# A change to a kernel

A Trainium2 kernel in raw Bass. Each change is traced through the code before it is run; then its result is given, and at the end why.

## The inputs

From the reference program:

~~~python
D_MODEL = 1024
BATCH = 1
SEQ = 512
DEPTH = 1
CHUNK = 64
N_HEADS = 8
HEAD_DIM = 64
D_ATTN = N_HEADS * HEAD_DIM
LEFT_CHUNKS = 8
BAND = (LEFT_CHUNKS + 1) * CHUNK
REL_CLIP = 128
N_REL = 2 * REL_CLIP + 1
D_CONV = D_MODEL // 2
CONV_W = 31
N_BRANCH = 2
D_IN = 2 * D_CONV + 3 * D_ATTN + N_BRANCH * D_MODEL
PEER_HEADS = 8
PEER_NKEYS = 128
PEER_N = PEER_NKEYS * PEER_NKEYS
PEER_DQ = 256
PEER_DH = PEER_DQ // 2
PEER_TOPK = 16
PEER_BLOCK = 128
EPS = 1e-6
NEG_INF = -1e30
kernel_name = 'hybrid_conv_chunkattn_peer_adaln'
_drawn_inputs = setup_inputs
def setup_inputs(seed: int = 0) -> dict:
    key = jax.random.key(seed)
    ks = jax.random.split(key, 24)
    f32 = jnp.float32
    def nrm(k, shape, scale):
        return jax.random.normal(k, shape, f32) * scale
    L, D = DEPTH, D_MODEL
    return {
        'x': nrm(ks[0], (BATCH, SEQ, D), 1.0),
        'c': nrm(ks[1], (BATCH, D), 1.0),
        'w_ada': nrm(ks[2], (L, D, 6 * D), 0.5 * D ** -0.5),
        'b_ada': nrm(ks[3], (L, 6 * D), 0.02),
        'norm1_g': 1.0 + nrm(ks[4], (L, D), 0.1),
        'norm2_g': 1.0 + nrm(ks[5], (L, D), 0.1),
        'w_in': nrm(ks[6], (L, D, D_IN), D ** -0.5),
        'conv_dw': nrm(ks[7], (L, CONV_W, D_CONV), CONV_W ** -0.5),
        'conv_b': nrm(ks[8], (L, D_CONV), 0.02),
        'conv_ln_g': 1.0 + nrm(ks[9], (L, D_CONV), 0.1),
        'conv_ln_b': nrm(ks[10], (L, D_CONV), 0.02),
        'w_conv_out': nrm(ks[11], (L, D_CONV, D), D_CONV ** -0.5),
        'q_norm_g': 1.0 + nrm(ks[12], (L, HEAD_DIM), 0.1),
        'k_norm_g': 1.0 + nrm(ks[13], (L, HEAD_DIM), 0.1),
        'rel_bias': nrm(ks[14], (L, N_HEADS, N_REL), 0.5),
        'w_attn_out': nrm(ks[15], (L, D_ATTN, D), D_ATTN ** -0.5),
        'w_out': nrm(ks[16], (L, D, D), D ** -0.5),
        'peer_wq': nrm(ks[17], (L, D, PEER_HEADS * PEER_DQ), D ** -0.5),
        'peer_keys': nrm(ks[18], (L, PEER_HEADS, 2, PEER_NKEYS, PEER_DH), PEER_DH ** -0.5),
        'peer_u': nrm(ks[19], (L, PEER_N, D), D ** -0.5),
        'peer_v': nrm(ks[20], (L, PEER_N, D), PEER_HEADS ** -0.5),
    }
def setup_inputs(seed=0):
    import zlib
    import numpy as np
    out = dict(_drawn_inputs(seed))
    spreads = {}
    factors = {'b_ada': 4.096,
     'norm1_g': 4.14,
     'norm2_g': 2.697,
     'conv_b': 8.0,
     'conv_ln_g': 4.216,
     'conv_ln_b': 23.077,
     'q_norm_g': 8.0,
     'k_norm_g': 8.0,
     'rel_bias': 4.995}
    for name, (base, spread) in spreads.items():
        noise = np.random.default_rng([zlib.crc32(name.encode()), seed]).standard_normal(out[name].shape)
        drawn = base * np.exp(spread * noise) if base else spread * noise
        out[name] = __import__('jax').numpy.asarray(drawn.astype(out[name].dtype))
    for name, factor in factors.items():
        out[name] = (out[name] * factor).astype(out[name].dtype)
    return out
~~~

## The kernel

This version passes the check below. Parts that the changes do not touch are left out, as marked.

~~~python
from contextlib import ExitStack
import numpy as np
import concourse.bass as bass
from concourse import mybir
ACT = mybir.ActivationFunctionType
ALU = mybir.AluOpType
AX = mybir.AxisListType
F32 = mybir.dt.float32
F32R = mybir.dt.float32r
U32 = mybir.dt.uint32
BF16 = mybir.dt.bfloat16
F16 = mybir.dt.float16
P = 128
T = 512
D = 1024
DC = D // P
TT = T // P
# ... lines 18 to 22 left out
CC = 4
# ... lines 24 to 35 left out
PAR_COLS = _at
GLU0, QK0, V0, MIX0 = 0, 8, 16, 20
# ... lines 38 to 93 left out
assert DOT_LAPS % 2 == 1
C_RING = 8
ADA = 6 * DC
# ... lines 97 to 103 stand in the diff
    return 2 * pair + r % 2, r // 2
def block_program(nc, w_front, w_sh, w_ada, c_d, par_d, const_d, selt_d, x_d, toep_d, keys_d, u_d, v_d, u_rows_d, g_d, a_d, x2_d, cond_d, out_d):
    ctx = ExitStack()
    with ctx:
        def sb(name, shape, dt=F32):
            return ctx.enter_context(nc.sbuf_tensor("sb_" + name, shape, dt))
        def sem(name):
            return ctx.enter_context(nc.semaphore(name))
        w_hi = sb("w_hi", [P, RING, 1024], F32R)
# ... lines 113 to 120 stand in the diff
        par = sb("par", [P, PAR_COLS])
        const = sb("const", [P, 5 * P])
        ones = sb("ones", [P, P])[:, :]
        htok = sb("htok", [P, D])
        selt = htok[0:16, :]
        mod = sb("mod", [P, ADA])
        small = sb("small", [P, 160])
        scr = sb("scr", [P, 13952])
# ... lines 129 to 135 left out
        def at(off, shape):
            n = int(np.prod(shape))
            v = scr[:, off:off + n]
            if len(shape) == 2:
                return v.rearrange("p (a b) -> p a b", b=shape[1])
            if len(shape) == 3:
                return v.rearrange("p (a b c) -> p a b c", b=shape[1], c=shape[2])
            return v
# ... lines 144 to 147 left out
        toep = at(6272, [2, T])
        toeps = [toep[:, 0, :], toep[:, 1, :], htok[:, 0:T], htok[:, T:2 * T]]
        r1 = 7296
        ada = at(r1, [4, 1024])
        ada2 = at(0, [2, 1024])
        cond2 = at(6272, [1024])
        pt = at(r1, [2, TT, T])
        gate = at(r1, [DC, T])
# ... lines 156 to 166 stand in the diff
        tmp = at(12928, [2, T])
        y_add, y_sq = tmp[:, 0, :], tmp[:, 1, :]
        scores = at(0, [TT, 2 * PH, NKEY])
        keys = at(8192, [2 * PH, NKEY])
        qf = at(10240, [2, T])
        wf = wide[:, :, :].rearrange("p a b -> p (a b)")
# ... lines 173 to 226 left out
        def lap_used(lap):
            if isinstance(lap, int) and lap >= DOT_LAPS:
                return EARLY_DOTS + DOT_LAPS * (2 * PICKS_LAP) + (lap - DOT_LAPS) * PICKS_LAP
# ... lines 230 to 236 stand in the diff
        par_in = sem("par_in")
        ones_ok = sem("ones_ok")
        x_in = [sem(f"x_in{i}") for i in range(2)]
        selt_in = sem("selt_in")
        sh_in = [sem(f"sh_in{i}") for i in range(DC)]
        condc_in = sem("condc_in")
# ... lines 243 to 255 stand in the diff
        keys_in = sem("keys_in")
        old_in = [sem(f"old_in{i}") for i in range(2)]
        new_in = [sem(f"new_in{i}") for i in range(2)]
# ... lines 259 to 262 left out
        w_round = sem("w_round")
        w_split = sem("w_split")
        w_used = sem("w_used")
        cond_ok = sem("cond_ok")
        cond_out = sem("cond_out")
        cond2_in = sem("cond2_in")
# ... lines 269 to 274 stand in the diff
        ms_ok = sem("ms_ok")
        rt_early = sem("rt_early")
        rt_ok = sem("rt_ok")
        a_pre = sem("a_pre")
        a_hi = sem("a_hi")
        a_lo = sem("a_lo")
# ... lines 281 to 335 left out
        t3_ok = sem("t3_ok")
        fin_ok = sem("fin_ok")
        def sums_read(n):
# ... lines 339 to 345 stand in the diff
                kind = MIX[n - MIX0]
                return (m_ok, kind[1] + 1) if kind[0] == "out" else (sig_ok, CC + 2 * kind[1] + kind[2] + 1)
# ... lines 348 to 350 left out
        def _(sp):
            for i in range(2):
                half = slice(i * DC // 2, (i + 1) * DC // 2)
                sp.dma_start(x[:, half, :], x_d[half].rearrange("c p t -> p c t")).then_inc(x_in[i], 16)
            def load(n, slot, src):
                if not isinstance(n, int) or n >= RING:
                    sp.wait_ge(w_split, n - RING + 1)
                return sp.dma_start(stage[:, slot, :], src.rearrange("a p n -> p (a n)"))
# ... lines 359 to 385 stand in the diff
                    load(turn * RING + slot, slot, w_front[bass.ds(turn * RING + slot, 1)]).then_inc(w_in[slot], 16)
            with sp.Fori(0, G_FIRST // RING) as turn:
                for slot in range(RING):
                    load(turn * RING + (FRONT + slot), slot, u_d[bass.ds(turn * RING + slot, 1)]).then_inc(w_in[slot], 16)
            def gate_write(part):
                sp.wait_ge(g_cp, (part + 1) * (TB // 4))
                sp.dma_start(g_d[:, :, part:part + 1, :].rearrange("a p n m -> p a (n m)"),
# ... lines 393 to 399 left out
            def tile_free(lap, first):
                if not first:
                    sp.wait_ge(c_mul, lap * (2 * LAP) - 2 * LAP)
            def old_g(lap, s, first=False):
                tile_free(lap, first)
                sp.dma_start(tiles[s][0], g_d[bass.ds(lap, 1)].rearrange("a p n m -> p (a n m)")).then_inc(old_in[s], 16)
# ... lines 406 to 409 left out
            def old_a(lap, s, first=False):
                tile_free(lap, first)
                for i in range(2):
                    sp.wait_ge(a_out[i], lap * (16 * LAP // 2) + 16 * LAP // 2)
                sp.dma_start(a_old[s], a_d[bass.ds(lap * LAP, LAP)].rearrange("a p t -> p a t")).then_inc(at_in[s], 16)
            def lap_loads(lap, s, first=False, last=False):
# ... lines 416 to 418 left out
                for k in range(LAP):
# ... lines 420 to 425 left out
                    if first and k == 0:
                        for i in range(2):
                            sp.wait_ge(gw_out[i], 16 * ND // TB // 2)
# ... lines 429 to 433 left out
                    if k == 1 and last:
                        sp.wait_ge(c_mul, 2 * LAP * (LAPS - 1))
                        sp.wait_ge(x2_out, 16)
                        sp.dma_start(xend, x2_d.rearrange("c p t -> p c t")).then_inc(x2_in, 16)
# ... lines 438 to 443 left out
            for m in range(DC):
                sp.wait_ge(fin_ok, m + 1)
                sp.dma_start(out_d[m], xend[:, m, :]).then_inc(out_in[m % 2], 16)
            for i in range(2):
                sp.wait_ge(out_in[i], 16 * DC // 2)
        @block.gpsimd
# ... lines 450 to 456 stand in the diff
                    pool.wait_ge(qkn_ok, DC)
                elif h >= 4:
                    pool.wait_ge(sb_ok, PAIR * (h // 2 - 1))
                pool.dma_start(toeps[h % 4], toep_d[:, h, :]).then_inc(toep_in[h % 2], 16)
                pool.wait_ge(toep_in[h % 2], 16 * (h // 2 + 1))
                nc.gpsimd.memset(toeps[h % 4][0:CHUNK, T - CHUNK:T], MASKED).then_inc(msk_ok, 1)
            pool.wait_ge(o_ok, HEADS * TT)
            pool.wait_ge(cond_out, 16)
            pool.dma_start(cond2, cond_d.to_broadcast([P, D])).then_inc(cond2_in, 16)
            for n in range(ADA_FIRST, ADA):
                if n >= ADA_FIRST + 2:
                    pool.wait_ge(ada_used, n - 1 - SH_ROW)
                pool.dma_start(ada2[:, n % 2, :], w_ada[n - SH_ROW]).then_inc(ada2_in[n % 2], 16)
            pool.wait_ge(m_ok, DC)
            pool.dma_start(keys[:, :, :], keys_d).then_inc(keys_in, 16)
            def split_unit(n, slot):
                pool.wait_ge(w_round, n + 1)
                if isinstance(n, int):
                    pool.wait_ge(w_split, n)
                else:
                    pool.nop(nofuse=True)
                nc.gpsimd.tensor_tensor(w_lo[:, slot, :], stage[:, slot, :], w_hi[:, slot, :].bitcast(F32),
                                        ALU.subtract).then_inc(w_split, 1)
# ... lines 480 to 511 left out
        def round_unit(act, n, slot):
            act.wait_ge(w_in[slot], 16 * (n // RING + 1) if isinstance(n, int) else n[1])
            nn = n if isinstance(n, int) else n[0]
            if not isinstance(n, int) or n >= RING:
                act.wait_ge(w_used, nn - RING + 1)
            nc.scalar.activation(w_hi[:, slot, :], stage[:, slot, :], ACT.Copy).then_inc(w_round, 1)
        @block.scalar
        def _(act):
            act.dma_start(cond_row, c_d).then_inc(condr_in, 16)
            act.dma_start(cond_col, c_d.rearrange("o (p k) -> (o p) k", k=DC)).then_inc(condc_in, 16)
            act.wait_ge(condc_in, 16)
            nc.scalar.activation(cond_col, cond_col, ACT.Silu).then_inc(condc_ok, 1)
            act.wait_ge(condb_ok, 2)
            for half in range(2):
                nc.scalar.activation(cond[:, half * 512:half * 512 + 512], UB[half][:, :], ACT.Silu).then_inc(cond_ok, 1)
            squares = 0
            def square(src, used):
                nonlocal squares
                if used > 0:
# ... lines 531 to 560 stand in the diff
                nc.scalar.activation(act_hi[:, m, :], wide[:, m, :], ACT.Copy).then_inc(a_hi, 1)
# ... lines 562 to 571 stand in the diff
                act.wait_ge(w_used, n + 1)
                if n < QK0:
# ... lines 574 to 578 left out
                elif n < V0:
                    nc.scalar.activation(wide[:, n - QK0, :], pb, ACT.Copy).then_inc(qk_ok, 1)
# ... lines 581 to 585 left out
            act.wait_ge(ms_ok, 2)
            nc.scalar.activation(rstd[0:16, :], rstd[0:16, :], ACT.Sqrt).then_inc(rt_ok, 1)
            act.wait_ge(cond_out, 16)
            for tt in range(TT):
# ... lines 590 to 593 left out
                nc.scalar.activation(vtok[:, tt, :], UB[tt][:, :], ACT.Copy).then_inc(v_ok, 1)
            for s in range(HEADS * TT + LAG + 1):
                if s < HEADS * TT:
                    act.wait_ge(sb_ok, s + 1)
                    nc.scalar.activation(sc(s), sc(s), ACT.Exp,
                                         bias=small[:, 120 + s % 8:121 + s % 8],
                                         accum_out=small[:, 128 + s % 8:129 + s % 8]).then_inc(e_ok, 1)
# ... lines 601 to 603 left out
                if 0 <= r < HEADS * TT:
# ... lines 605 to 609 left out
                    nc.scalar.activation(pt[:, h % 2, 0:q + 1, q * P:(q + 1) * P],
                                         UB[r % 2][:, 0:n].rearrange("p (b q) -> p b q", q=P),
                                         ACT.Copy).then_inc(pt_ok, 1)
# ... lines 613 to 618 left out
            nc.scalar.activation(mix_hi[:, CC + 3, :], UB[3][:, :], ACT.Copy).then_inc(a_hi, 1)
            hi += 1
            def mix_evac(n):
                kind = MIX[n - MIX0]
                if kind[0] == "gate":
                    _, m, br = kind
                    act.wait_ge(w_used, n + 1)
                    nc.scalar.activation(gate[:, m, :] if br else wide[:, m, :], UB[n % 4][:, :], ACT.Sigmoid).then_inc(sig_ok, 1)
            for n in range(MIX0, WOUT0):
                if n == Y_SQ:
                    act.wait_ge(ms_ok, 4)
                    nc.scalar.activation(rstd, rstd, ACT.Sqrt).then_inc(rt_ok, 1)
# ... lines 631 to 639 left out
                if n == Y_OUT - 2:
                    for i in range(CC):
                        act.wait_ge(y_nrm, i + 1)
                        nc.scalar.activation(y[:, i, :], y[:, i, :], ACT.Silu, scale=col("ln_g", i),
                                             bias=col("ln_b", i)).then_inc(y_act, 1)
                        act.wait_ge(y_act, i + 1)
                        nc.scalar.activation(mix_hi[:, i, :], y[:, i, :], ACT.Copy).then_inc(a_hi, 1)
                        hi += 1
            def merged_round(m):
# ... lines 649 to 652 left out
                nc.scalar.activation(act_hi[:, m, :], wide[:, m, :], ACT.Copy).then_inc(a_hi, 1)
                hi += 1
            for m in range(DC):
                merged_round(m)
            for n in range(WOUT0, WQ0):
# ... lines 658 to 669 stand in the diff
                    half = int(m == DC - 1)
                    act.wait_ge(ht_ok, 4 * half + 4)
                    nc.scalar.activation(htok[:, half * 512:half * 512 + 512], XB[half][:, :], ACT.Copy).then_inc(ht_cp, 1)
            def wq_evac(c):
# ... lines 674 to 677 left out
                nc.scalar.activation(qf[:, c % 2, :], UB[n % 4][:, :], ACT.Copy).then_inc(qf_ok, 1)
            def ks_evac(c):
                act.wait_ge(ks_ok, c + 1)
                nc.scalar.activation(scores[:, :, c, :], XB[c % 2][:, :].rearrange("p (t k) -> p t k", t=TT),
                                     ACT.Copy).then_inc(sc_ok, 1)
# ... lines 683 to 691 left out
            nc.scalar.activation(rank_of.rearrange("p (r c) -> p r c", c=P),
                                 iota16.rearrange("p (r o) -> p r o", o=1).to_broadcast([P, TOPK, P]),
                                 ACT.Copy).then_inc(ro_ok, 1)
# ... lines 695 to 787 left out
            for half in range(2):
                for tt in (0, 2):
                    act.wait_ge(o_sum, half * DT + tt + 1)
                    nc.scalar.activation(oend[:, tt, half * 512:half * 512 + 512], bank[half * DT + tt][:, :],
                                         ACT.Copy).then_inc(o_cp[tt], 1)
        @block.vector
        def _(dve):
# ... lines 795 to 803 left out
            def split_unit(n, slot):
                dve.wait_ge(w_round, n + 1)
                nc.vector.tensor_tensor(w_lo[:, slot, :], stage[:, slot, :], w_hi[:, slot, :].bitcast(F32),
                                        ALU.subtract).then_inc(w_split, 1)
            lo = 0
            def lo_part(dst, src, hi_ap):
                nonlocal lo
                dve.wait_ge(a_hi, lo + 1)
                nc.vector.tensor_tensor(dst, src, hi_ap.bitcast(F32), ALU.subtract).then_inc(a_lo, 1)
                lo += 1
            def ada_unit(n, src, by, arrived, value):
                dve.wait_ge(arrived, value)
                nc.vector.tensor_tensor_reduce(src, src, by, 1.0, 0.0, ALU.mult, ALU.add,
                                               mod[:, n:n + 1]).then_inc(ada_used, 1)
            def ada_rest(n):
                if n == ADA_FIRST:
                    dve.wait_ge(cond2_in, 16)
                ada_unit(n, ada2[:, n % 2, :], cond2, ada2_in[n % 2], 16 * ((n - ADA_FIRST) // 2 + 1))
            nc.vector.memset(ones, 1.0).then_inc(ones_ok, 1)
# ... lines 823 to 838 stand in the diff
            def norm_scale(width):
                count["ms"] = count.get("ms", 0) + 1
# ... lines 841 to 856 stand in the diff
                ada_first(DC + m)
                dve.wait_ge(ada_used, ADA_ORDER.index(DC + m) + 1)
                nc.vector.scalar_tensor_tensor(out=small[:, 8 + m:9 + m], in0=mod[:, DC + m:DC + m + 1],
                                               scalar=small[:, 48 + m:49 + m], in1=col("g1", m),
                                               op0=ALU.add, op1=ALU.mult).then_inc(mod_ok, 1)
            def shift_col(m):
# ... lines 863 to 891 stand in the diff
                    w, i = k2 // 2, 2 * pair + k2 % 2
                    src, wt = u[:, i, w:w + T], col("dw", i * TAPS + w)
                    if w == 0:
                        dve.wait_ge(u_ok, i + 1)
                        dve.wait_ge(msk_ok, 1)
                        ins = nc.vector.tensor_scalar(y[:, i, :], src, wt, col("conv_b", i), ALU.mult, ALU.add)
# ... lines 898 to 903 left out
            done = 0
            for n in range(MIX0):
                if QUAD - 2 <= n <= V0:
                    split_unit(n + 2, (n + 2) % RING)
                if n == V0:
                    done = conv(done, 7)
                    split_unit(n + 3, (n + 3) % RING)
                j = n - 1
                if 0 <= j < QK0 and j % 2 == 1:
                    i = j // 2
                    dve.wait_ge(w_used, j + 1)
                    dve.wait_ge(sig_ok, i + 1)
# ... lines 916 to 922 stand in the diff
                    dve.wait_ge(rt_ok, 2)
                    nc.vector.reciprocal(rstd[0:16, :], rstd[0:16, :]).then_inc(ms_ok, 1)
                if n > V0:
                    for m in range((n - V0 - 1) * 3, min((n - V0) * 3, 8)):
                        dve.wait_ge(rb_ok, m + 1)
                        dve.wait_ge(qk_ok, m + 1)
                        nc.vector.scalar_tensor_tensor(out=wide[:, m, :], in0=wide[:, m, :],
                                                       scalar=small[:, 40:41] if m < 4 else col("kg"),
                                                       in1=XB[m % 2][:, :], op0=ALU.mult, op1=ALU.mult
                                                       ).then_inc(qkn_ok, 1)
                        done = conv(done, (4, 3, 2, 3, 3, 2, 3, 2)[m])
                if 4 <= n <= V0:
                    done = conv(done, 6 if n < V0 else 5)
            def o_lo(pair):
                nonlocal lo
                dve.wait_ge(a_hi, lo + 1)
                nc.vector.tensor_tensor(mix_lo[:, CC + pair, :], UB[2 + pair % 2][:, :],
                                        mix_hi[:, CC + pair, :].bitcast(F32), ALU.subtract).then_inc(a_lo, 1)
                lo += 1
            for s in range(HEADS * TT + 4):
# ... lines 943 to 947 left out
                if s < HEADS * TT:
# ... lines 949 to 957 left out
                    nc.vector.tensor_scalar(small[:, 120 + s % 8:121 + s % 8], small[:, 112 + s % 8:113 + s % 8], -1.0,
                                            None, ALU.mult).then_inc(sb_ok, 1)
                if 0 <= r < HEADS * TT:
                    dve.wait_ge(ri_ok, r + 1)
                    nc.vector.tensor_scalar(sc(r), sc(r), small[:, 136 + r % 8:137 + r % 8],
                                            None, ALU.mult).then_inc(p_ok, 1)
                if s >= PAIR + 11 and (s - 11) % PAIR == 0:
                    o_lo((s - 11) // PAIR - 1)
            def merge(m):
                n = MIX0 + MIX.index(("out", m))
                dve.wait_ge(w_used, n + 1)
                dve.wait_ge(sig_ok, CC + 2 * m + 2)
# ... lines 970 to 972 left out
                nc.vector.tensor_tensor(wide[:, m, :], wide[:, m, :], gate[:, m, :], ALU.add).then_inc(m_ok, 1)
            split_unit(MIX0, MIX0 % RING)
            done = conv(done, 4)
# ... lines 976 to 979 left out
            for n in range(MIX0, Y_SUM):
                split_unit(n + 3, (n + 3) % RING)
                done = conv(done, 6)
# ... lines 983 to 985 left out
            dve.wait_ge(tap_ok, CC * TAPS)
            for i in range(1, CC):
                if i > 1:
                    dve.wait_ge(ys_ok, i - 1)
                nc.vector.tensor_tensor(y_add, y[:, 0, :] if i == 1 else y_add, y[:, i, :], ALU.add).then_inc(ys_ok, 1)
            dve.wait_ge(y_sum, 1)
            link(nc.vector.tensor_scalar(rstd, XB[0][:, :], 1.0 / 512, None, ALU.mult))
# ... lines 993 to 1004 stand in the diff
            for n in range(Y_SQ + 3, Y_OUT + 1):
                split_unit(n, n % RING)
# ... lines 1007 to 1009 left out
            for i in range(CC):
                lo_part(mix_lo[:, i, :], y[:, i, :], mix_hi[:, i, :])
            split_unit(Y_OUT + 1, (Y_OUT + 1) % RING)
# ... lines 1013 to 1027 left out
            dve.wait_ge(ada_used, n1 - SH_ROW)
# ... lines 1029 to 1032 left out
            for n in range(WOUT0, WQ0 + 1):
                if n < WQ0:
                    split_unit(n + 2, (n + 2) % RING)
                    ada_rest(ADA_FIRST + n - MIX0)
                m = n - 1 - WOUT0
                if m >= 0:
                    dve.wait_ge(w_used, n)
                    nc.vector.scalar_tensor_tensor(out=x[:, m, :], in0=UB[(n - 1) % 4][:, :],
# ... lines 1041 to 1051 stand in the diff
                    normal(m)
                if m >= 2:
                    lo_part(act_lo[:, m - 2, :], wide[:, m - 2, :], act_hi[:, m - 2, :])
            def first_level(tt, h):
                if h == 0 and tt == 0:
                    dve.wait_ge(a_lo, lo)
# ... lines 1058 to 1109 left out
            def indices(tt, piece):
# ... lines 1111 to 1140 left out
                if part < 2 and rest == 3:
                    if tt >= 1 and part == 0:
                        dve.wait_ge(ijt_ok, tt)
                    sums = eights[:, part, :, :].rearrange("p r k -> p (r k)")
# ... lines 1145 to 1191 left out
            def hot_batch(it, n, first):
# ... lines 1193 to 1196 left out
                parts = bw[:, it % 2, n, :, :].rearrange("p m (a o b) -> p (m a) o b", o=1, b=2)
# ... lines 1198 to 1256 left out
            def lap_ops(j, off, dots=True, last=False):
# ... lines 1258 to 1262 left out
                def add(k):
                    n = 4 * (k // 2) + 2 + k % 2 if dots else k
                    before = n - 1 if k % 2 or not dots else n - 3
                    if isinstance(lap, int) and lap == 0 and k == 0:
                        seen = None
                    elif isinstance(lap, int) and lap == DOT_LAPS and k == 0:
                        seen = lap_used(lap)
                    else:
                        seen = lap_used(lap) + (before + 1)
# ... lines 1272 to 1307 left out
            for half in range(2):
                dve.wait_ge(o_sum, half * DT + 2)
                nc.vector.tensor_copy(oend[:, 1, half * 512:half * 512 + 512], bank[half * DT + 1][:, :]).then_inc(o_cp[1], 1)
                if half == 0:
                    dve.wait_ge(x2_in, 16)
                for m in range(half * DC // 2, (half + 1) * DC // 2):
                    dve.wait_ge(t3_ok, m + 1)
                    nc.vector.scalar_tensor_tensor(out=xend[:, m, :], in0=bank[(m + 6) % 8][:, :],
                                                   scalar=mod[:, 5 * DC + m:5 * DC + m + 1], in1=xend[:, m, :],
                                                   op0=ALU.mult, op1=ALU.add).then_inc(fin_ok, 1)
        @block.tensor
        def _(pe):
            sums = 0
            def sum_squares(m, n, lhs=None, out=None):
                nonlocal sums
                pe.wait_ge(sq_ok, sums + 1)
                nc.tensor.matmul(STAT[:, :] if out is None else out, ones if lhs is None else lhs,
                                 sq[:, sums % 2, :], start=(m == 0), stop=(m == n - 1)).then_inc(sq_used, 1)
                sums += 1
            def product(out, slot, dcs, rhs_hi, rhs_lo, col0=0, inside=None):
                for i, dc in enumerate(dcs):
# ... lines 1329 to 1331 left out
                    nc.tensor.matmul(out, w_hi[:, slot, w], rhs_hi[:, dc, :], start=(i == 0), stop=False)
                    nc.tensor.matmul(out, w_hi[:, slot, w], rhs_lo[:, dc, :], start=False, stop=False)
                    last = nc.tensor.matmul(out, w_lo[:, slot, w], rhs_hi[:, dc, :], start=False,
                                            stop=(i == len(dcs) - 1))
                return last
            def unit(n, inside=None):
                pe.wait_ge(w_split, n + 1)
                if n >= 4:
# ... lines 1340 to 1348 stand in the diff
                            pe.wait_ge(*sums_read(j - 4))
                    out = UB[j % 4][:, :]
                    nc.tensor.matmul(out, w_hi[:, j % RING, w], act_hi[:, dc, :], start=(dc == 0), stop=False)
                    nc.tensor.matmul(out, w_hi[:, j % RING, w], act_lo[:, dc, :], start=False, stop=False)
# ... lines 1353 to 1369 stand in the diff
                last.then_inc(sq_used, DC)
            def norm_spread(k):
                for tt in range(TT):
                    pe.wait_ge(dg_ok, k * TT + tt + 1)
# ... lines 1374 to 1385 stand in the diff
                    nc.tensor.matmul(IDLE[k][:, :], lhs, rhs, start=True, stop=True)
            pe.wait_ge(ones_ok, 1)
            pe.wait_ge(condr_in, 16)
            for half in range(2):
                nc.tensor.matmul(UB[half][:, :], ones[0:1, :], cond_row[:, half * 512:half * 512 + 512], start=True, stop=True
# ... lines 1391 to 1412 stand in the diff
                    sum_squares(n - 1 - QK0, DC, sel[:, n - 1 - QK0, :], STAT[0:16, :])
            sum_squares(DC - 1, DC, sel[:, DC - 1, :], STAT[0:16, :])
            pe.wait_ge(selt_in, 16)
            pe.wait_ge(par_in, 32)
            pe.wait_ge(w_split, MIX0 - 1)
            def spread(m):
                if m == 0:
                    pe.wait_ge(ms_ok, 3)
# ... lines 1421 to 1433 left out
            for tt in range(TT):
                pe.wait_ge(*sums_read(V0 - 4 + tt))
                t = slice(tt * P, (tt + 1) * P)
                if tt == 0:
                    v_part(tt, slice(0, RING - 1))
                    pe.wait_ge(w_split, MIX0)
                    v_part(tt, slice(RING - 1, RING)).then_inc(v_sum, 1)
# ... lines 1441 to 1499 left out
            def mix_unit(n):
                kind = MIX[n - MIX0]
                if kind[0] == "gate":
                    if n - MIX0 < 4 and n % 4 >= 2:
                        pe.wait_ge(a_lo, DC + CC)
# ... lines 1505 to 1507 left out
                pe.wait_ge(w_split, n + 1)
# ... lines 1509 to 1511 left out
                if m == 0:
                    pe.wait_ge(a_lo, DC + 2 * CC)
                product(UB[n % 4][:, :], n % RING, range(CC), mix_hi, mix_lo)
                product(XB[m % 2][:, :], n % RING, range(CC, 2 * CC), mix_hi, mix_lo).then_inc(w_used, 1)
            for n in range(MIX0, Y_SUM):
                mix_unit(n)
            pe.wait_ge(ys_ok, CC - 1)
            nc.tensor.matmul(XB[0][:, :], ones, y_add, start=True, stop=True).then_inc(y_sum, 1)
            unit(Y_SUM)
            def y_squares():
                pe.wait_ge(yq_ok, CC - 1)
                nc.tensor.matmul(STAT[:, :], ones, y_sq, start=True, stop=True).then_inc(sq_used, CC)
            unit(Y_SQ, inside=y_squares)
            sums += CC
            for n in range(Y_SQ + 1, WOUT0):
                mix_unit(n)
            merged_lo = DC + 2 * CC
            for dc in range(DC):
                chunk(WOUT0, 2, dc, merged_lo)
# ... lines 1531 to 1537 stand in the diff
            h2_lo = merged_lo + DC
            def key_scores(c):
# ... lines 1540 to 1562 left out
            def slab(t, per, b):
                q = t * per + b
                pe.wait_ge(w_split, q + (FRONT + 1))
# ... lines 1566 to 1684 left out
def layouts(i):
# ... lines 1686 to 1701 left out
    w_ada = w["w_ada"][0].T.reshape(ADA, P, D)
    dw = w["conv_dw"][0].reshape(TAPS, CC, P).transpose(2, 1, 0).reshape(P, CC * TAPS)
    par = np.concatenate([cols(w["b_ada"][0]), cols(w["norm1_g"][0]), cols(w["norm2_g"][0]), dw,
                          cols(w["conv_b"][0]), cols(w["conv_ln_g"][0]), cols(w["conv_ln_b"][0]),
                          np.tile(w["q_norm_g"][0], 2)[:, None], np.tile(w["k_norm_g"][0], 2)[:, None]], axis=1)
    const = np.zeros((P, 5 * P), np.float32)
# ... lines 1708 to 1743 left out
~~~

## The check

Each version is built for the chip and then run in the instruction-level simulator with its race detector on. The run must end, and the outputs must be finite and agree with the reference within bounds. A version can fail by a data race, a semaphore race, a deadlock, NaN or inf, wrong values, a read of memory that it has not written, or a refusal by the build. The simulator fills memory that was never written with NaN and refuses most reads of bytes that still belong to an earlier tile. The race detector takes semaphore waits and drains, with what follows from them, as order. Queue order serves between TensorE's matmuls and transposes, except in the row-tile case below; on another engine it does not order a compute instruction's write after an earlier compute instruction's read, whatever the distance. It also counts as data races, when nothing orders them, two engines on one PSUM bank and 32-partition quadrant, reads included; two matmuls from different row tiles of one tiling mode into one bank and quadrant; and two Pool instructions in which different Q7 cores both read or both write the same 16 partitions, the cores being counted from each operand's start partition. A wait on an engine's compute instruction covers its earlier compute instructions. Most reads of SBUF or PSUM bytes last written under another tensor's name are refused, padding included.

## Change 1, to the kernel above

~~~diff
--- before.py
+++ after.py
@@ -97,7 +97,11 @@
 ADA_FIRST = 2 * DC
 SH_ROW = 4
 QUAD = 4
-ADA_ORDER = (8, 4, 9, 10, 5, 11, 6, 12, 7, 13, 14, 15)
+POOL_FIRST_UNITS = (2, 3)
+CHUNKS = ([(0, 0), (1, 0)], [(0, 1), (1, 1), (2, 0)],
+          [(0, 2), (1, 2), (2, 1), (2, 2), (3, 0), (3, 1), (3, 2)]) + tuple([(n, dc) for n in range(QUAD)] for dc in range(3, DC))
+VECTOR_SQUARES = (1, 2, 3, 5, 7)
+ADA_ORDER = (8, 9, 10, 11, 4, 12, 5, 13, 6, 14, 7, 15)
 assert sorted(ADA_ORDER) == list(range(SH_ROW, ADA_FIRST))
 def att(s):
     pair, r = divmod(s, PAIR)
@@ -113,8 +117,10 @@
         w_lo = sb("w_lo", [P, RING, 1024], F32R)
         act_hi = sb("act_hi", [P, DC, T], F32R)
         act_lo = sb("act_lo", [P, DC, T], F32R)
+        mix_at = nc.sbuf_base
         mix_hi = sb("mix_hi", [P, DC, T], F32R)
         mix_lo = sb("mix_lo", [P, DC, T], F32R)
+        spare = nc.alloc_sbuf_tensor_at("sb_spare", [P, 2 * DC * T], F32, offset=mix_at)
         stage = sb("stage", [P, RING, 1024])
         x = sb("x", [P, DC, T])
         wide = sb("wide", [P, DC, T])
@@ -156,11 +162,15 @@
         sq = at(11392, [2, T])
         rstd = at(12416, [T])
         cond = at(0, [1024])
-        sqsum = (at(1024, [T]), at(10240, [T]))
+        sqsum = at(10240, [T])
+        factors = at(1024, [T])
         sh_w = at(2176, [DC, SH_ROW * P])
-        sh_row = scr[0:1, 1536:1536 + SH_ROW * P]
         cond_row = scr[0:1, 12928:12928 + D]
         cond_col = small[:, 24:24 + DC]
+        def ada_col(n):
+            if n < 4:
+                return ada[:, n, :]
+            return spare[:, (n - 4) * D:(n - 3) * D]
         def sc(s):
             h, q = att(s)
             return at(11392 + h % 2 * (TT * (TT + 1) // 2 * P) + q * (q + 1) // 2 * P, [(q + 1) * P])
@@ -230,7 +240,7 @@
             return lap * (2 * PICKS_LAP) + EARLY_DOTS
         bank = [ctx.enter_context(nc.psum_tensor(f"bank{b}", [P, 512], F32)) for b in range(8)]
         SB = bank[0:4]
-        SHR, SHC = bank[0], bank[2]
+        SHC = bank[2]
         IDLE = bank[3], bank[0], bank[7]
         STAT, XB = bank[1], (bank[2], bank[3])
         UB = bank[4:8]
@@ -243,13 +253,14 @@
         condc_ok = sem("condc_ok")
         condr_in = sem("condr_in")
         condb_ok = sem("condb_ok")
-        sh_sum = sem("sh_sum")
-        sh_cp = sem("sh_cp")
         shm_ok = sem("shm_ok")
         dg_ok = sem("dg_ok")
         nb_ok = sem("nb_ok")
         shc_ok = sem("shc_ok")
-        ada_in = [sem(f"ada_in{i}") for i in range(4)]
+        ada_in = [sem(f"ada_in{i}") for i in range(ADA_FIRST - SH_ROW)]
+        sx_act = sem("sx_act")
+        sx_dve = sem("sx_dve")
+        nf_ok = sem("nf_ok")
         ada2_in = [sem(f"ada2_in{i}") for i in range(2)]
         w_in = [sem(f"w_in{i}") for i in range(RING)]
         toep_in = [sem(f"toep_in{i}") for i in range(2)]
@@ -269,6 +280,7 @@
         ada_used = sem("ada_used")
         mod_ok = sem("mod_ok")
         n_pre = sem("n_pre")
+        np_ok = sem("np_ok")
         sq_ok = sem("sq_ok")
         sa_ok = sem("sa_ok")
         sq_used = sem("sq_used")
@@ -339,7 +351,7 @@
             if n < QK0:
                 return (sig_ok if n % 2 == 0 else u_ok), n // 2 + 1
             if n < V0:
-                return sq_ok, DC + n - QK0 + 1
+                return sq_ok, n - QK0 + 1
             if n < MIX0:
                 return v_ok, n - V0 + 1
             if n < WOUT0:
@@ -359,27 +371,20 @@
             def sh_load(k):
                 sp.dma_start(sh_w[:, k, :], w_sh[k]).then_inc(sh_in[k], 16)
             def ada_load(n):
-                if n >= 4:
-                    sp.wait_ge(ada_used, n - 3)
-                sp.dma_start(ada[:, n % 4, :], w_ada[n]).then_inc(ada_in[n % 4], 16)
+                sp.dma_start(ada_col(n), w_ada[n]).then_inc(ada_in[n], 16)
             def front_load(n):
                 load(n, n, w_front[n:n + 1]).then_inc(w_in[n], 16)
+            sp.dma_start(par[:, :], par_d).then_inc(par_in, 16)
+            sp.dma_start(const[:, :], const_d).then_inc(par_in, 16)
             ada_load(0)
-            sh_load(0)
-            sh_load(1)
-            sp.dma_start(const[:, :], const_d).then_inc(par_in, 16)
-            sp.dma_start(par[:, :], par_d).then_inc(par_in, 16)
-            sh_load(2)
-            sh_load(3)
-            ada_load(1)
-            ada_load(2)
-            for k in range(4, DC):
+            for k in range(DC):
                 sh_load(k)
             front_load(0)
             front_load(1)
+            ada_load(1)
             front_load(2)
             front_load(3)
-            for n in range(3, ADA_FIRST - SH_ROW):
+            for n in range(2, ADA_FIRST - SH_ROW):
                 ada_load(n)
             with sp.Fori(1, FRONT // RING) as turn:
                 for slot in range(RING):
@@ -450,7 +455,16 @@
         def _(pool):
             pool.wait_ge(cond_ok, 2)
             pool.dma_start(cond_d, cond[0:1, :]).then_inc(cond_out, 16)
-            pool.wait_ge(sh_cp, 1)
+            pool.wait_ge(nf_ok, 1)
+            for m in range(2, DC):
+                if m == DC - 1:
+                    for n in POOL_FIRST_UNITS:
+                        pool.wait_ge(w_round, n + 1)
+                        pool.wait_ge(w_split, n)
+                        nc.gpsimd.tensor_tensor(w_lo[:, n, :], stage[:, n, :], w_hi[:, n, :].bitcast(F32),
+                                                ALU.subtract).then_inc(w_split, 1)
+                nc.gpsimd.tensor_tensor(wide[:, m, :], x[:, m, :], factors, ALU.mult).then_inc(np_ok, 1)
+            pool.wait_ge(shm_ok, 1)
             nc.gpsimd.memset(u[:, :, 0:TAPS - 1], 0.0).then_inc(msk_ok, 1)
             for h in range(HEADS):
                 if h in (2, 3):
@@ -531,30 +545,31 @@
                     act.wait_ge(sq_used, used)
                 nc.scalar.activation(sq[:, squares % 2, :], src, ACT.Square).then_inc(sq_ok, 1)
                 squares += 1
-            def norm_square(m, k):
+            def norm_square(m):
                 if m >= 2:
-                    act.wait_ge(sa_ok, k * (DC - 2) + max(m - 2, 1))
+                    act.wait_ge(sa_ok, max(m - 2, 1))
                 square(x[:, m, :], squares - 1 if m < 2 else 0)
             for m in range(DC):
                 if m % (DC // 2) == 0:
                     act.wait_ge(x_in[m // (DC // 2)], 16)
-                norm_square(m, 0)
+                if m not in VECTOR_SQUARES:
+                    nc.scalar.activation(wide[:, m, :], x[:, m, :], ACT.Square).then_inc(sx_act, 1)
             act.wait_ge(ones_ok, 2)
             nc.scalar.activation(small[:, 42:43], ones[:, 0:1], ACT.Sqrt).then_inc(rt_early, 1)
-            def token_roots(n):
+            def token_roots(n, sums):
                 act.wait_ge(ms_ok, n)
-                nc.scalar.activation(small[:, 32:32 + TT], small[:, 32:32 + TT], ACT.Sqrt, scale=1.0 / D, bias=small[:, 41:42]
+                nc.scalar.activation(small[:, 32:32 + TT], sums, ACT.Sqrt, scale=1.0 / D, bias=small[:, 41:42]
                                      ).then_inc(rt_ok, 1)
-            token_roots(1)
-            for n in range(2):
-                round_unit(act, n, n)
-            act.wait_ge(sh_sum, 1)
-            nc.scalar.activation(sh_row, SHR[0:1, 0:SH_ROW * P], ACT.Copy).then_inc(sh_cp, 1)
-            round_unit(act, 2, 2)
+            token_roots(1, STAT[:, 0:TT])
+            act.wait_ge(n_pre, 2)
+            nc.scalar.activation(factors, STAT[:, :], ACT.Copy).then_inc(nf_ok, 1)
             hi = 0
             def norm_chunk(m, done, scale, shift):
                 nonlocal hi
-                act.wait_ge(n_pre, done + m + 1)
+                if done or m < 2:
+                    act.wait_ge(n_pre, (2 if done else 0) + m + 1)
+                else:
+                    act.wait_ge(np_ok, m - 1)
                 nc.scalar.activation(wide[:, m, :], wide[:, m, :], ACT.Identity, scale=scale, bias=shift
                                      ).then_inc(a_pre, 1)
                 act.wait_ge(a_pre, done + m + 1)
@@ -562,10 +577,14 @@
                 hi += 1
             for m in range(DC):
                 act.wait_ge(mod_ok, m + 1)
-                act.wait_ge(shc_ok, max(m, SH_ROW) + 1)
+                act.wait_ge(shc_ok, max(m + 1, SH_ROW))
                 norm_chunk(m, 0, small[:, 8 + m:9 + m], mod[:, m:m + 1])
                 if m == 0:
-                    round_unit(act, QUAD - 1, QUAD - 1)
+                    round_unit(act, 0, 0)
+                    round_unit(act, 1, 1)
+                if m == 1:
+                    round_unit(act, 2, 2)
+                    round_unit(act, 3, 3)
                     act.dma_start(selt, selt_d).then_inc(selt_in, 16)
             def evac(n):
                 pb = UB[n % 4][:, :]
@@ -658,12 +677,12 @@
                 m = n - WOUT0 - 1
                 if m >= 0:
                     act.wait_ge(x2_ok, m + 1)
-                    norm_square(m, 1)
+                    norm_square(m)
                 round_unit(act, n + 3, (n + 3) % RING)
             nc.scalar.activation(small[:, 43:44], ones[:, 0:1], ACT.Sqrt).then_inc(rt_early, 1)
             act.wait_ge(x2_ok, DC)
-            norm_square(DC - 1, 1)
-            token_roots(5)
+            norm_square(DC - 1)
+            token_roots(5, small[:, 32:32 + TT])
             for m in range(DC):
                 norm_chunk(m, DC, small[:, 16 + m:17 + m], mod[:, 3 * DC + m:3 * DC + m + 1])
                 if m in (5, DC - 1):
@@ -823,16 +842,16 @@
             nc.vector.memset(small[:, 41:42], EPS).then_inc(ones_ok, 1)
             def ada_first(c):
                 n = ADA_ORDER.index(c)
-                ada_unit(c, ada[:, n % 4, :], cond, ada_in[n % 4], 16 * (n // 4 + 1))
-            def add_squares(m, k):
-                seen = k * (DC - 2) + m - 1
-                dve.wait_ge(sq_ok, k * (2 * DC + CC) + m + 1)
+                ada_unit(c, ada_col(n), cond, ada_in[n], 16)
+            def add_squares(m):
+                dve.wait_ge(sq_ok, DC + CC + m + 1)
                 if m >= 2:
-                    dve.wait_ge(sa_ok, seen)
-                nc.vector.tensor_tensor(sqsum[k], sq[:, 0, :] if m == 1 else sqsum[k], sq[:, m % 2, :], ALU.add
+                    dve.wait_ge(sa_ok, m - 1)
+                nc.vector.tensor_tensor(sqsum, sq[:, 0, :] if m == 1 else sqsum, sq[:, m % 2, :], ALU.add
                                         ).then_inc(sa_ok, 1)
-            for m in range(1, DC - 1):
-                add_squares(m, 0)
+            for m in VECTOR_SQUARES:
+                dve.wait_ge(x_in[m // (DC // 2)], 16)
+                nc.vector.tensor_tensor(wide[:, m, :], x[:, m, :], x[:, m, :], ALU.mult).then_inc(sx_dve, 1)
             dve.wait_ge(par_in, 32)
             link(nc.vector.tensor_scalar(small[:, 40:41], col("qg"), HD ** -0.5, None, ALU.mult))
             link(nc.vector.tensor_scalar(small[:, 48:48 + DC], col("b_ada", DC, DC), 1.0, None, ALU.add))
@@ -841,16 +860,18 @@
                 nc.vector.tensor_scalar(rstd, STAT[:, :], 1.0 / width, EPS, ALU.mult, ALU.add).then_inc(ms_ok, 1)
                 dve.wait_ge(rt_ok, count["ms"])
                 link(nc.vector.reciprocal(rstd, rstd))
-            def token_scale(k):
+            def token_diagonals():
                 count["ms"] = count.get("ms", 0) + 1
-                dve.wait_ge(sq_used, DC + k * (2 * DC + CC))
-                nc.vector.tensor_reduce(small[:, 32:32 + TT], STAT[:, 0:2 * TT].rearrange("p (a t) -> p t a", a=2), AX.X, ALU.add
-                                        ).then_inc(ms_ok, 1)
                 dve.wait_ge(rt_ok, count["ms"])
                 link(nc.vector.reciprocal(small[:, 36:36 + TT], small[:, 32:32 + TT]))
                 for tt in range(TT):
                     nc.vector.tensor_scalar(rstd[:, tt * P:(tt + 1) * P], ident, small[:, 36 + tt:37 + tt], None, ALU.mult
                                             ).then_inc(dg_ok, 1)
+            def token_scale():
+                dve.wait_ge(sq_used, 2 * DC + CC)
+                nc.vector.tensor_reduce(small[:, 32:32 + TT], STAT[:, 0:2 * TT].rearrange("p (a t) -> p t a", a=2), AX.X, ALU.add
+                                        ).then_inc(ms_ok, 1)
+                token_diagonals()
             def normal(m):
                 nc.vector.tensor_tensor(wide[:, m, :], x[:, m, :], STAT[:, :], ALU.mult).then_inc(n_pre, 1)
             def scale_col(m):
@@ -863,29 +884,24 @@
                 ada_first(m)
                 dve.wait_ge(ada_used, ADA_ORDER.index(m) + 1)
                 nc.vector.tensor_tensor(mod[:, m:m + 1], mod[:, m:m + 1], col("b_ada", m), ALU.add).then_inc(shc_ok, 1)
+            token_diagonals()
             dve.wait_ge(cond_ok, 2)
             scale_col(0)
-            token_scale(0)
-            shift_col(SH_ROW)
             dve.wait_ge(nb_ok, 1)
             normal(0)
             normal(1)
-            scale_col(1)
-            split_unit(0, 0)
-            split_unit(1, 1)
             dve.wait_ge(shm_ok, 1)
             nc.vector.tensor_tensor(mod[:, 0:SH_ROW], SHC[:, 0:SH_ROW], col("b_ada", 0, SH_ROW), ALU.add).then_inc(shc_ok, SH_ROW)
-            for m in range(DC):
-                if 0 < m < DC - 1:
-                    normal(m + 1)
-                if 0 < m < DC - 1:
-                    scale_col(m + 1)
+            lo_part(act_lo[:, 0, :], wide[:, 0, :], act_hi[:, 0, :])
+            for n in range(QUAD):
+                if n not in POOL_FIRST_UNITS:
+                    split_unit(n, n)
+            for m in range(1, DC):
+                scale_col(m)
+                if SH_ROW <= m + 1 < DC:
+                    shift_col(m + 1)
                 lo_part(act_lo[:, m, :], wide[:, m, :], act_hi[:, m, :])
-                if m == 0:
-                    for n in range(2, QUAD):
-                        split_unit(n, n)
-                elif SH_ROW + m < DC:
-                    shift_col(SH_ROW + m)
+            dve.wait_ge(w_split, QUAD)
             def conv(first, n):
                 for k in range(first, min(first + n, CC * TAPS)):
                     pair, k2 = divmod(k, 2 * TAPS)
@@ -916,7 +932,7 @@
                     nc.vector.tensor_tensor(u[:, i, TAPS - 1:], tmp[:, i % 2, :], UB[j % 4][:, :],
                                             ALU.mult).then_inc(u_ok, 1)
                 if n == V0:
-                    dve.wait_ge(sq_used, 2 * DC)
+                    dve.wait_ge(sq_used, DC)
                     count["ms"] += 1
                     nc.vector.tensor_scalar(rstd[0:16, :], STAT[0:16, :], 1.0 / HD, EPS, ALU.mult, ALU.add
                                             ).then_inc(ms_ok, 1)
@@ -993,12 +1009,12 @@
             for i in range(CC):
                 nc.vector.tensor_tensor(y[:, i, :], y[:, i, :], rstd, ALU.subtract).then_inc(y_ok, 1)
             for i in range(1, CC):
-                dve.wait_ge(sq_ok, 2 * DC + i + 1)
+                dve.wait_ge(sq_ok, DC + i + 1)
                 if i > 1:
                     dve.wait_ge(yq_ok, i - 1)
                 nc.vector.tensor_tensor(y_sq, sq[:, 0, :] if i == 1 else y_sq, sq[:, i % 2, :], ALU.add).then_inc(yq_ok, 1)
             split_unit(Y_SUM + 3, (Y_SUM + 3) % RING)
-            dve.wait_ge(sq_used, 2 * DC + CC)
+            dve.wait_ge(sq_used, DC + CC)
             norm_scale(512)
             for i in range(CC):
                 nc.vector.tensor_tensor(y[:, i, :], y[:, i, :], rstd, ALU.mult).then_inc(y_nrm, 1)
@@ -1041,11 +1057,11 @@
                                                    scalar=mod[:, 2 * DC + m:2 * DC + m + 1], in1=x[:, m, :],
                                                    op0=ALU.mult, op1=ALU.add).then_inc(x2_ok, 1)
                 if m >= 2:
-                    add_squares(m - 1, 1)
+                    add_squares(m - 1)
             dve.wait_ge(ada_used, ADA - SH_ROW)
             link(nc.vector.tensor_tensor(mod[:, n1:ADA], mod[:, n1:ADA], col("b_ada", n1, ADA - n1), ALU.add))
             dve.wait_ge(step, count["step"])
-            token_scale(1)
+            token_scale()
             dve.wait_ge(nb_ok, 2)
             for m in range(DC + 2):
                 if m < DC:
@@ -1340,9 +1356,11 @@
                     pe.wait_ge(*sums_read(n - 4))
                 product(UB[n % 4][:, :], n % RING, range(DC), act_hi, act_lo, inside=inside).then_inc(w_used, 1)
             def chunk(n, width, dc, first_lo):
-                pe.wait_ge(a_lo, first_lo + dc + 1)
-                w = slice(dc * P, (dc + 1) * P)
-                for j in range(n, n + width):
+                parts([(j, dc) for j in range(n, n + width)], first_lo + dc + 1)
+            def parts(which, lows):
+                pe.wait_ge(a_lo, lows)
+                for j, dc in which:
+                    w = slice(dc * P, (dc + 1) * P)
                     if dc == 0:
                         pe.wait_ge(w_split, j + 1)
                         if j >= 4:
@@ -1353,17 +1371,23 @@
                     last = nc.tensor.matmul(out, w_lo[:, j % RING, w], act_hi[:, dc, :], start=False, stop=(dc == DC - 1))
                     if dc == DC - 1:
                         last.then_inc(w_used, 1)
-            def norm_sums(k):
+            def token_sums(m):
+                for tt in range(TT):
+                    last = nc.tensor.matmul(STAT[:, tt:tt + 1], wide[:, m, tt * P:(tt + 1) * P], ones[:, 0:1],
+                                            start=(m == 0 and tt == 0), stop=(m == DC - 1 and tt == TT - 1))
+                if m == DC - 1:
+                    last.then_inc(ms_ok, 1)
+            def norm_sums():
                 nonlocal sums
-                pe.wait_ge(sa_ok, (k + 1) * (DC - 2))
+                pe.wait_ge(sa_ok, DC - 2)
                 for tt in range(TT):
-                    nc.tensor.matmul(STAT[:, tt:tt + 1], sqsum[k][:, tt * P:(tt + 1) * P], ones[:, 0:1], start=True, stop=True)
-                    if k and tt % 2:
+                    nc.tensor.matmul(STAT[:, tt:tt + 1], sqsum[:, tt * P:(tt + 1) * P], ones[:, 0:1], start=True, stop=True)
+                    if tt % 2:
                         keep_warm(1, 1)
                 sums += DC
                 pe.wait_ge(sq_ok, sums)
                 for tt in range(TT):
-                    if k and tt == 2:
+                    if tt == 2:
                         keep_warm(1, 1)
                     last = nc.tensor.matmul(STAT[:, TT + tt:TT + tt + 1], sq[:, 1, tt * P:(tt + 1) * P], ones[:, 0:1],
                                             start=True, stop=True)
@@ -1374,12 +1398,13 @@
                     last = nc.tensor.matmul(STAT[:, tt * P:(tt + 1) * P], ones, rstd[:, tt * P:(tt + 1) * P],
                                             start=True, stop=True)
                 last.then_inc(nb_ok, 1)
-            def shift_rows(k):
+            def shift_columns(k):
                 pe.wait_ge(sh_in[k], 16)
-                last = nc.tensor.matmul(SHR[0:1, 0:SH_ROW * P], cond_col[:, k:k + 1], sh_w[:, k, :],
-                                        start=(k == 0), stop=(k == DC - 1))
+                for m in range(SH_ROW):
+                    last = nc.tensor.matmul(SHC[:, m:m + 1], sh_w[:, k, m * P:(m + 1) * P], cond_col[:, k:k + 1],
+                                            start=(k == 0 and m == 0), stop=(k == DC - 1 and m == SH_ROW - 1))
                 if k == DC - 1:
-                    last.then_inc(sh_sum, 1)
+                    last.then_inc(shm_ok, 1)
             def keep_warm(n, k):
                 lhs, rhs = ((ones, x[:, 0, :]), (mix_hi[:, 0, 0:P], mix_hi[:, 0, :]), (act_hi[:, 0, 0:P], act_hi[:, 0, :]))[k]
                 for _ in range(n):
@@ -1391,22 +1416,20 @@
                                  ).then_inc(condb_ok, 1)
             for _ in range(14):
                 nc.tensor.matmul(IDLE[0][:, 0:P], ones, ones, start=True, stop=True)
+            for m in range(DC):
+                if m in VECTOR_SQUARES:
+                    pe.wait_ge(sx_dve, VECTOR_SQUARES.index(m) + 1)
+                else:
+                    pe.wait_ge(sx_act, m + 1 - sum(v < m for v in VECTOR_SQUARES))
+                token_sums(m)
             pe.wait_ge(condc_ok, 1)
-            pe.wait_ge(x_in[0], 16)
             for k in range(DC):
-                shift_rows(k)
-                if k == 1:
-                    norm_sums(0)
                 if k == 3:
                     norm_spread(0)
-            keep_warm(1, 0)
-            pe.wait_ge(sh_cp, 1)
-            for m in range(SH_ROW):
-                last = nc.tensor.matmul(SHC[:, m:m + 1], sh_row[:, m * P:(m + 1) * P], ones[0:1, 0:1], start=True, stop=True)
-            last.then_inc(shm_ok, 1)
+                shift_columns(k)
             keep_warm(3, 0)
             for dc in range(DC):
-                chunk(0, QUAD, dc, 0)
+                parts(CHUNKS[dc], dc + 1)
             for n in range(QUAD, V0):
                 unit(n)
                 if n > QK0:
@@ -1531,7 +1554,7 @@
             for n in range(WOUT0 + 2, WQ0):
                 unit(n)
             keep_warm(6, 1)
-            norm_sums(1)
+            norm_sums()
             keep_warm(4, 1)
             norm_spread(1)
             keep_warm(6, 1)
~~~

### Trace

1. The diff, hunk by hunk.
- Constants: `POOL_FIRST_UNITS`, `CHUNKS`, `VECTOR_SQUARES`, a new `ADA_ORDER`.
- `spare` is laid over mix_hi/mix_lo. `factors` sits at scr 1024..1536, and only one `sqsum` remains, at 10240. `ada_col` picks ada or spare.
- SHR, sh_row, sh_sum and sh_cp go. There are twelve `ada_in`, plus sx_act, sx_dve, nf_ok, np_ok.
- `sums_read` drops DC. SP reorders its loads and drops the ada_used waits.
- Pool multiplies wide[2..7], splits units 2 and 3, then waits shm_ok before the u memset.
- ACT: squares 0, 4, 6 into wide, roots from STAT, `factors` copy, moved rounds.
- DVE: squares 1, 2, 3, 5, 7, `token_diagonals`, a new first loop, shifted sq counts.
- PE: `parts`, `token_sums`, `shift_columns`, one `norm_sums`.

2. `CHUNKS` coverage. Entry 0 has (0,0),(1,0). Entry 1 has (0,1),(1,1),(2,0). Entry 2 has (0,2),(1,2),(2,1),(2,2),(3,0),(3,1),(3,2). That is all 12 pairs for dc 0..2, each unit's dc ascending, so `start=(dc == 0)` comes first in each UB bank. Entries 3..7 take all four units. Lows are dc+1, so (3,0) under a_lo≥3 is safe. `chunk` passes `first_lo + dc + 1`, the old value.

3. `spare`: 2·8·512 = 8192 floats, equal to mix_hi plus mix_lo. ada_col(11) is 7168..8192, inside. Are bytes read under a foreign name? The DMA writes spare and `ada_unit` reads spare under ada_in[n]≥16. The later users of mix_hi and mix_lo write them under those names: ACT rounds behind sb_ok, and DVE `o_lo` behind a_hi. The ada_used waits of `scale_col` and `shift_col` precede those on DVE, and ACT's waits on later DVE instructions cover earlier ones. Closed, given that `nc.sbuf_base` names the next allocation, which the printed lines imply but do not define.

4. ada buffers. Loads n=0..3 go to distinct `ada` slots and 4..11 to distinct spare blocks, so the dropped slot wait has nothing to protect. DVE order: 8; then m=1: 9; m=2: 10; m=3: 11, 4; m=4: 12, 5; m=5: 13, 6; m=6: 14, 7; m=7: 15. This equals `ADA_ORDER`, so each wait at index+1 is the unit just issued. The host reorder of w_ada is in left-out lines.

5. Squares in wide. PE waits: m=0 sx_act≥1, m=1,2,3 sx_dve≥1,2,3, m=4 sx_act≥5−3=2, m=5 sx_dve≥4, m=6 sx_act≥7−4=3, m=7 sx_dve≥5. All are exact. Who overwrites wide? `normal(0)` and `normal(1)` follow nb_ok, incremented after all token_sums on PE. Pool's wide[2..7] follow nf_ok, behind n_pre≥2, thus behind nb_ok too.

6. `token_sums` in STAT: only m=0, tt=0 has start. Does tt=1 add to stale data? The Trainium skill's page on PSUM says first_mm clears the bits of the whole 2 KiB bank on the written quadrants, and a later matmul overwrites where the bit is clear. Columns 1..3 overwrite at m=0 and add from m=1. `shift_columns` in bank 2 uses the same idiom. norm_spread between k=2 and k=3 writes bank 1, not 2, so no bits are lost.

7. shift_columns meaning: out[i, m] = sum over p of sh_w[p,k,m·128+i]·cond_col[p,k], summed over k. That is the old row product transposed. Operands are 128×128 and 128×1 fp32 in SBUF, legal. sh_in[k] and condc_ok are waited.

8. STAT bank conflicts. PE's ms_ok 1 → ACT root read → rt_ok 1 → DVE dg_ok → norm_spread → nb_ok → DVE normals → n_pre 2 → ACT factors copy. Each hop is a wait. The next PE write into STAT is the q/k sum, behind sq_ok from ACT. ident is under par_in 32. SHC's read precedes lo_part(0), so PE's later bank 2 writes are behind a_lo.

9. ms_ok is now first incremented by PE. Could a DVE increment meet ACT's wait for 1? DVE's first is at n==V0, after it waited rt_ok 1. No.

10. Deadlock hunt at the start.
- ACT chunk 0 needs mod_ok 1, shc_ok 4, n_pre 1, all before DVE's lo_part(0).
- ACT then rounds 0 and 1, DVE splits 0 and 1 (w_split 2), then scale_col(1). ACT chunk 1 needs shc_ok max(2,4)=4, and then rounds 2 and 3.
- Pool multiplies m=2..6, waits w_round 3 and w_split 2, splits 2; waits 4 and 3, splits 3; then multiplies m=7.
- ACT chunk m waits np_ok m−1: chunk 2 → 1, chunk 6 → 5, chunk 7 → 6. For chunk 4, shc_ok 5 comes from shift_col(4) at m=3; for chunk 7, 8 comes at m=6. No cycle.

11. w_split as a semaphore: 1, 2 from DVE, 3 and 4 from Pool after w_split≥2, and DVE's `wait_ge(w_split, QUAD)` precedes its split of unit 4. Increments are strictly ordered and SP's slot waits keep their meaning.

12. Counts. sq_ok: q/k 8, y 12, second norm 20. add_squares waits 12+m+1, and y waits 8+i+1. PE's norm_sums reaches sums=20. sq_used: DVE waits 8, 12, 20, matching. Parity is kept since 8 is even. sa_ok restarts at 0: m−1 and max(m−2,1) agree, norm_sums wants 6, produced by m=1..6. n_pre in the second norm is 2+m+1, matching two earlier increments. a_pre stays at 8. Some square calls are left out; the visible form, `squares - 1`, is relative.

13. scr reuse. `factors` takes the old sqsum[0] bytes, clear of cond (0..1024) and sh_w (2176 up). Pool is its last reader; ACT has waited np_ok 6 before any later tensor there. The u memset waited for sh_cp, which covered sh_w reads; shm_ok is on the last sh_w matmul and covers them too. The exact u offset is left out.

14. Removed `pe.wait_ge(x_in[0], 16)`: keep_warm reads x[:, 0, :] on PE, now after sx_act≥1, which ACT issues behind x_in[0]. Pool's tensor_tensor operands are all SBUF, lane-aligned. Pool reads x from both halves: nf_ok carries both x_in waits.

15. Weighing. No visible fault remains. The riskiest access is spare over mix_hi/mix_lo, closed by ada_in[n] before reads and by the DVE-to-ACT waits before the mix writes. Next is the shared w_split, closed by Pool's `wait_ge(w_split, n)` and DVE's wait for QUAD. Leftover risk is in the unprinted lines and the address helper. The forecast is a pass.

Verdict before the run: it passes the check (chance of passing: 82 in 100).

### Result

The version passed the check. It also gave the right result on a Trainium2 chip.

## Why change 1 passed

A near version deadlocked:

~~~text
DeadlockException: Deadlock detected!
simulate(): machine quiescent with 17 timeline(s) still parked — deadlock:
  core 0 I-13192: parked on SemWait { wait: SyncWait { sync_type: semaphore, id: 158, ant_name: Some("w_split"), wait_mode: sem_ge_reg, wait_value: None, wait_reg: Some("SP_tmp_88") }, receive_overhead_ns: 0 }
  core 0 I-1843: parked on SemWait { wait: SyncWait { sync_type: semaphore, id: 120, ant_name: Some("shc_ok"), wait_mode: sem_ge_imm, wait_value: Some(5), wait_reg: None }, receive_overhead_ns: 4 }
[cut]
~~~

From that version to this one:

~~~diff
--- before.py
+++ after.py
@@ -578,5 +578,5 @@
             for m in range(DC):
                 act.wait_ge(mod_ok, m + 1)
-                act.wait_ge(shc_ok, max(m, SH_ROW) + 1)
+                act.wait_ge(shc_ok, max(m + 1, SH_ROW))
                 norm_chunk(m, 0, small[:, 8 + m:9 + m], mod[:, m:m + 1])
                 if m == 0:
~~~

The easiest place to break is ACT's wait before each `norm_chunk`. DVE adds `SH_ROW` = 4 to `shc_ok` in one step, then goes to `lo_part(act_lo[:, 0, :], ...)`, which needs `a_hi` from ACT's chunk 0. The fifth increment now comes from `shift_col(4)`, called in DVE's loop at m=3, after that `lo_part`.

`act.wait_ge(shc_ok, max(m + 1, SH_ROW))` asks for 4, 4, 4, 4, 5, 6, 7, 8. `shift_col(m + 1)` at m=3, 4, 5, 6 gives 5, 6, 7, 8, each before DVE's `lo_part` of that same m. So chunks 0 to 3 need only the first four, and each later chunk waits for exactly the shift it reads.

The near version kept `max(m, SH_ROW) + 1`, which is 5 at m=0. Its message shows I-1843 parked on `shc_ok` with value 5, the value that this ACT wait asks for at m=0. ACT would wait for DVE's fifth increment while DVE waits for `a_hi` from ACT. No `round_unit` runs, so `w_split` stays put and SP's parked `w_split` wait is likely a consequence. The old kernel could ask for 5, because `shift_col(SH_ROW)` stood before its chunk loop. The rule comes from the code: a wait must not need an increment that itself lies behind that wait.

The trace in hindsight. The forecast was right. Step 10 decided it: it recounted `max(2,4)=4`, placed the fifth increment at m=3 and the eighth at m=6, and found no cycle. The closing step ranked `spare` and `w_split` as riskiest rather than `shc_ok`, though the count itself had been closed. Steps 3, 4, 12 and 13 rested partly on what the printed lines do not define, the address from `nc.sbuf_base`, or on left-out lines: the host order of `w_ada`, some `square` calls and the offset of `u`. The passing check and the correct result on the chip settle these doubts for this version.

To carry over. When a change moves producers of a counted semaphore behind work that depends on the waiter, recount the waiter's value at its first trip, at the boundary trip and at its last against the increments issued by then.
